# A change to a kernel

A Trainium2 kernel in raw Bass. Each change is traced through the code before it is run; then its result is given, and at the end why.

## The inputs

From the reference program:

~~~python
D_MODEL = 1024
BATCH = 1
SEQ = 1024
DEPTH = 1
GRID_W = 64
D_MIX = D_MODEL
GDN_WIDTH = D_MIX // 2
NA_WIDTH = D_MIX - GDN_WIDTH
GDN_HEAD_DIM = 128
GDN_HEADS = GDN_WIDTH // GDN_HEAD_DIM
NA_HEAD_DIM = 64
NA_HEADS = NA_WIDTH // NA_HEAD_DIM
CONV_WIDTH = 5
GDN_CHUNK = 64
GDN_CONV_CH = 3 * GDN_WIDTH
NA_WIN_R = 8
NA_WIN_C = 16
NA_QBLK_C = 16
NA_KSPAN_C = NA_QBLK_C + NA_WIN_C
D_FF = 4 * D_MODEL
DEEPNORM_ALPHA = (2 * DEPTH) ** 0.25
DEEPNORM_BETA = (8 * DEPTH) ** -0.25
LN_EPS = 1e-5
RMS_EPS = 1e-6
SPLIT_POINTS = (3 * GDN_WIDTH, 4 * GDN_WIDTH, 4 * GDN_WIDTH + 2 * GDN_HEADS, 4 * GDN_WIDTH + 4 * GDN_HEADS)
D_IN = 4 * GDN_WIDTH + 4 * GDN_HEADS + 3 * NA_WIDTH
_first_inputs = first_inputs
_narrow_inputs = first_inputs
HEAD_DIM = 64
N_HEADS = 8
N_KV_HEADS = 2
GQA_GROUP = N_HEADS // N_KV_HEADS
ATTN_WIDTH = N_HEADS * HEAD_DIM
KV_WIDTH = N_KV_HEADS * HEAD_DIM
CONV_WIDTH_2 = D_MODEL - ATTN_WIDTH
MIX_WIDTH = ATTN_WIDTH + CONV_WIDTH_2
WINDOW = 128
def setup_inputs(seed=0):
    out = dict(first_inputs(seed))
    for name, value in second_inputs(seed + 1).items():
        if name != "x":
            out[name + "_2"] = value
    for name, value in third_inputs(seed + 2).items():
        if name != "x":
            out[name + "_3"] = value
    return out
def setup_inputs(seed=0):
    import zlib
    import numpy as np
    out = dict(_drawn_inputs(seed))
    spreads = {}
    factors = {'meta_tokens_3': 5.038,
     'norm_mix_w_3': 3.19,
     'b_gate_3': 5.749,
     'gla_norm_w_3': 17.429,
     'norm_mlp_w_3': 8.0}
    for name, (base, spread) in spreads.items():
        noise = np.random.default_rng([zlib.crc32(name.encode()), seed]).standard_normal(out[name].shape)
        drawn = base * np.exp(spread * noise) if base else spread * noise
        out[name] = jnp.asarray(drawn.astype(out[name].dtype))
    for name, factor in factors.items():
        out[name] = (out[name] * factor).astype(out[name].dtype)
    return out
~~~

## The kernel

This version passes the check below. Parts that the changes do not touch are left out, as marked.

~~~python
from contextlib import ExitStack
import numpy as np
import concourse.bass as bass
from concourse import mybir
F32 = mybir.dt.float32
F32R = mybir.dt.float32r
I32 = mybir.dt.int32
ALU = mybir.AluOpType
ACT = mybir.ActivationFunctionType
AX = mybir.AxisListType
P = 128
D = 1024
DC = D // P
T = 1024
HALF = 512
TC = T // P
HB = HALF // P
# ... lines 18 to 20 left out
META = 16
W = META + HALF
# ... lines 23 to 29 left out
GRID = 64
# ... lines 31 to 50 left out
CONSTS = {}
_n = 0
for _name, _w in [("ident", 128), ("ones", 128), ("ones_half", 128), ("fold", 64)]:
    CONSTS[_name] = (_n, _w)
# ... lines 55 to 65 left out
    for name, (first, width) in CONSTS.items():
# ... lines 67 to 78 left out
def lay_gdn_levels():
    s = np.arange(P)
    out = np.zeros((P, 2, P), np.float32)
    for d in range(2):
        for l in range(GDN_LEVELS):
            b, n = 1 << l, GRID >> l
            first = P - (P >> l)
# ... lines 86 to 92 left out
def build_program(nc, g):
    ctx = ExitStack()
    with ctx:
        base = -(-nc.sbuf_base // 64) * 64
        end = nc.sbuf_usable_end // 64 * 64
        class Region:
            def __init__(self, start, stop):
                self.at, self.stop = start, stop
            def take(self, name, shape, dt=F32):
                size = -(-4 * int(np.prod(shape[1:])) // 32) * 32
                assert self.at + size <= self.stop, (name, self.at + size - self.stop)
                t = nc.alloc_sbuf_tensor_at(name, shape, dt, offset=self.at)
                self.at += size
                return t
# ... lines 107 to 110 left out
        def const(name):
            return consts[:, CONSTS[name][0]:CONSTS[name][0] + CONSTS[name][1]]
        keep = Region(base, end)
        x_at = keep.at
        xT = keep.take("xT", [P, DC, T])
        w_raw, w_lo, w_hi = [], [], []
        for z in range(SLOTS):
            w_lo.append(Region(keep.at, end).take(f"w_lo{z}", [P, UNIT], F32R))
# ... lines 119 to 124 stand in the diff
        a = keep.take("a", [P, 2, 2, DC, W], F32R)
        ops_end = keep.at
        a_half = (ops_end - arena) // 2
# ... lines 128 to 133 stand in the diff
        h_lo = mlp.take("h_lo", [P, RING, HALF], F32R)
        u_act = mlp.take("u_act", [P, 2, HALF])
        u_sq = mlp.take("u_sq", [P, 2, HALF])
        out_at = mlp.at
        ps = ctx.enter_context(nc.psum_tensor("ps", [P, 8, HALF], F32))
# ... lines 139 to 157 left out
        class Unit:
            def __init__(self, kind, src=None, half=0, j=0, gr=0, pool="bg", meta=False, gate=None):
                self.kind, self.src, self.half, self.j, self.gr, self.pool = kind, src, half, j, gr, pool
# ... lines 161 to 164 left out
        NV = 4
# ... lines 166 to 201 left out
        def split_dve(dve, u):
            dve.wait_ge(w_hi_done[u.z], u.turn + 1)
            nc.vector.tensor_tensor(w_lo[u.z][:, :], w_raw[u.z][:, :], w_hi[u.z][:, :].bitcast(F32),
                                    ALU.subtract).then_inc(w_split[u.z], 1)
# ... lines 206 to 289 left out
        def unit_dve(dve, u):
# ... lines 291 to 314 left out
            if u.kind == "out":
# ... lines 316 to 318 left out
                one = xT[:, u.j, u.half * HALF:(u.half + 1) * HALF]
# ... lines 320 to 330 left out
        def mix_split_dve(dve, h, src, turn, chunks):
            for c in chunks:
                dve.wait_ge(mix_hi[h], DC * turn + c + 1)
                nc.vector.tensor_tensor(a[:, h, 1, c, META:W], src[:, c, :], a[:, h, 0, c, META:W].bitcast(F32),
                                        ALU.subtract).then_inc(mix_ready[h], 1)
        def mix_gate(turn):
            return lambda pe, h, k: pe.wait_ge(mix_ready[h], DC * turn + k + 1)
        n_names = ["pre", "sum", "cen", "sq", "rs", "scaled", "hi", "split"]
        n_sem = [{name: sem(f"n_{name}{h}") for name in n_names} for h in range(2)]
        n_count = [{name: 0 for name in n_names} for h in range(2)]
        class Norm:
            def __init__(self, half, gamma, beta=None, eps="eps6", split=True, res=None, after=None, chained=False, scratch=None, first=False):
                self.half, self.gamma, self.beta, self.eps, self.split, self.res = half, gamma, beta, eps, split, res
                self.after, self.chained, self.x = after, chained, tokens(half)
                self.q = mixh if scratch is None else scratch
                self.rs = self.q[:, DC - 1, :]
# ... lines 347 to 353 stand in the diff
            def wait(self, eng, name, n):
                eng.wait_ge(self.s[name], self.at[name] + n)
            def gate(self):
                return lambda pe, h, k: pe.wait_ge(self.s["split"], self.at["split"] + k + 1)
        def sums(pe, m, bank):
            nc.tensor.matmul(ps[:, bank, :], const("ones"), m.q[:, 0, :], start=True, stop=True).then_inc(m.s["sum"], 1)
        def rstd_act(act, m, bank, nth):
            m.wait(act, "sum", nth)
            nc.scalar.activation(m.rs, ps[:, bank, :], ACT.Ln, bias=param(m.eps), scale=1.0 / D).then_inc(m.s["rs"], 1)
            m.wait(act, "rs", 1)
            nc.scalar.activation(m.rs, m.rs, ACT.Exp, scale=-0.5).then_inc(m.s["rs"], 1)
        def square_act(m, i):
            nc.scalar.activation(m.q[:, 4 * i:4 * i + 4, :], m.x[:, 4 * i:4 * i + 4, :], ACT.Square).then_inc(m.s["sq"], 1)
        def hi_act(act, m, c, src, bias):
            m.wait(act, "scaled", c + 1)
            if bias is None:
# ... lines 370 to 377 stand in the diff
            m.wait(dve, "pre", n + 1)
            nc.vector.tensor_tensor(m.q[:, 0, :], m.q[:, 0, :], m.q[:, 1, :], ALU.add).then_inc(m.s["pre"], 1)
        def scale_dve(m, c, out):
            nc.vector.scalar_tensor_tensor(out, m.x[:, c, :], param(m.gamma, c), m.rs, op0=ALU.mult, op1=ALU.mult)\
                .then_inc(m.s["scaled"], 1)
        LN_STEPS, RMS_STEPS = 8, 7
        def ln_pe(pe, m):
            yield
            m.wait(pe, "pre", 3)
# ... lines 387 to 394 stand in the diff
            yield
            yield
            m.wait(act, "cen", 1)
            square_act(m, 0)
            yield
# ... lines 400 to 413 left out
        def ln_dve(dve, m):
            m.start(dve)
            nc.vector.tensor_tensor(m.q[:, 0:4, :], m.x[:, 0:4, :], m.x[:, 4:8, :], ALU.add).then_inc(m.s["pre"], 1)
            fold_on_dve(dve, m, 1)
            yield
            m.wait(dve, "sum", 1)
            for i in range(2):
                part = m.x[:, 4 * i:4 * i + 4, :]
                nc.vector.scalar_tensor_tensor(part, ps[:, m.bank, :].unsqueeze(1).to_broadcast([P, 4, HALF]), -1.0 / D, part,
# ... lines 423 to 431 stand in the diff
                x = m.x[:, c, :]
                m.wait(dve, "hi", c + 1)
                nc.vector.scalar_tensor_tensor(a[:, m.half, 1, c, META:W], x, param(m.beta, c), a[:, m.half, 0, c, META:W].bitcast(F32),
                                               op0=ALU.add, op1=ALU.subtract).then_inc(m.s["split"], 1)
# ... lines 436 to 449 left out
                    low(c)
            yield
        RMS_PARTS = [(0, 3), (3, 6), (6, 8)]
        def rms_pe(pe, m):
# ... lines 454 to 461 stand in the diff
            m.start(act)
            square_act(m, 0)
            yield
            square_act(m, 1)
# ... lines 466 to 468 left out
            yield
            for c0, c1 in RMS_PARTS:
                for c in range(c0, c1) if m.split else ():
                    hi_act(act, m, c, m.q[:, c % 6, :], None)
# ... lines 473 to 482 stand in the diff
                m.wait(dve, "hi", c + 1)
                nc.vector.tensor_tensor(a[:, m.half, 1, c, META:W], m.q[:, c % 6, :], a[:, m.half, 0, c, META:W].bitcast(F32),
                                        ALU.subtract).then_inc(m.s["split"], 1)
            m.wait(dve, "rs", 2)
# ... lines 487 to 503 left out
        def last_pe(pe, m):
            for _ in range(3):
                yield
            m.wait(pe, "pre", 3)
            for i, c in enumerate([0, 6, 7]):
                if c >= 6:
                    m.wait(pe, "sq", c - 2)
                last = nc.tensor.matmul(ps[:, m.bank, :], const("ones"), m.q[:, c, :], start=(i == 0), stop=(i == 2))
            last.then_inc(m.s["sum"], 1)
            yield
        def last_act(act, m):
            for j in range(3):
                own_free(act, finals_of(m)[j])
                nc.scalar.activation(m.q[:, 2 * j:2 * j + 2, :], m.x[:, 2 * j:2 * j + 2, :], ACT.Square).then_inc(m.s["sq"], 1)
                if 2 * j < POOL_TILES:
                    m.wait(act, "sq", j + 1)
# ... lines 520 to 522 left out
            for c in (6, 7):
# ... lines 524 to 527 left out
                nc.scalar.activation(m.q[:, c, :], m.x[:, c, :], ACT.Square).then_inc(m.s["sq"], 1)
            m.wait(act, "sum", 1)
# ... lines 530 to 534 left out
        def last_fold_dve(dve, m):
            m.wait(dve, "pre", 2)
            nc.vector.tensor_tensor(m.q[:, 0, :], m.q[:, 0, :], m.q[:, 1, :], ALU.add).then_inc(m.s["pre"], 1)
        def last_dve(dve, m):
            yield
            for j in (1, 2):
                m.wait(dve, "sq", j + 1)
                if j == 2:
                    m.wait(dve, "pre", 1)
                nc.vector.tensor_tensor(m.q[:, 0:2, :], m.q[:, 0:2, :], m.q[:, 2 * j:2 * j + 2, :], ALU.add).then_inc(m.s["pre"], 1)
# ... lines 545 to 571 left out
        main = Region(mix_end, end)
# ... lines 573 to 579 left out
        staged_at = main.at
        staged = main.take("staged", [P, T])
        n_zq = [Region(staged_at + 2048 * i, end).take(f"n_zq{i}", [P, NP, P]) for i in range(2)]
        main_tail = Region(staged_at + 4096, end)
        o_part = Region(ops_end, mix_end)
# ... lines 585 to 587 left out
        g_sqh = Region(ops_end, mix_end).take("g_sqh", [P, T], F32R)
        g_sql = Region(ops_end + 4 * T, mix_end).take("g_sql", [P, T], F32R)
        first_rows = Region(ops_end + 8 * T, mix_end)
        g_row0 = [first_rows.take(f"g_row0{d}", [P, GH, P]) for d in range(2)]
        g_dec0 = [Region(ops_end + (4 + 2 * d) * T, mix_end).take(f"g_dec0{d}", [P, GH, P]) for d in range(2)]
        g_qk0 = [Region(ops_end + (12 + 2 * d) * T, mix_end).take(f"g_qk0{d}", [P, GH, P]) for d in range(2)]
        xs = Region(x_at, x_at + 4 * DC * T)
# ... lines 595 to 601 stand in the diff
        n_mask = xs2.take("n_mask", [P, GRID])
        G_LOG, G_CUM, G_TOT, G_BETA, G_NEGDEC, G_KDEC, G_LAST, G_TMP = range(8)
        G_CUMB, G_NCUM = G_TOT, G_TMP
        def gate(i):
            return g_gates[:, i].rearrange("p d c h -> p (d c h)")
        x_res = [sem(f"x_res{h}") for h in range(2)]
        g_names = ["tap", "silu", "sq", "sum", "ln", "rs", "norm", "tr", "vt"]
# ... lines 609 to 638 left out
        def nv1_pe(pe, u):
# ... lines 640 to 645 left out
            end = u.j == NV - 1
            for at, b in enumerate(NV_LAST if end else range(TC)):
                t0 = META + P * (b % HB)
# ... lines 649 to 661 left out
        def nv1_act(act):
            for at, b in enumerate(NV_LAST):
                if at < TC - 1:
                    act.wait_ge(nv_pe, at + 1)
# ... lines 666 to 677 left out
        def conv1_dve(dve, i):
# ... lines 679 to 684 left out
            for tap in range(NT):
                w = param("conv_w", NT * i + tap)
                if tap == 0:
                    ins = nc.vector.tensor_scalar(out[:, :], g_raw[:, 0:T], w, None, ALU.mult)
                else:
                    dve.wait_ge(gp["tap"], NT * i + tap)
                    ins = nc.vector.scalar_tensor_tensor(out[:, :], g_raw[:, tap:tap + T], w, out[:, :], op0=ALU.mult, op1=ALU.add)
                ins.then_inc(gp["tap"], 1)
# ... lines 693 to 780 left out
            nc.tensor.matmul(ps[:, 6, 0:64], const("ones"), gate(G_LOG), start=True, stop=True).then_inc(gg_sum, 1)
# ... lines 782 to 844 left out
        def front_pe(pe):
            a_half, b_half = ln_in
            def add(bank, tile, start, stop):
                return nc.tensor.matmul(ps[:, bank, :], const("ones"), tile, start=start, stop=stop)
            def squares(m, bank):
                for i in range(DC // 2):
                    m.wait(pe, "sq", i + 1)
                    for c in (2 * i, 2 * i + 1):
                        last = add(bank, m.q[:, c, :], c == 0, c == DC - 1)
                last.then_inc(m.s["sum"], 1)
# ... lines 855 to 886 left out
        def front_act(act):
            a_half, b_half = ln_in
            def squares(m):
                for i in range(DC // 2):
                    m.wait(act, "cen", i + 1)
                    two = slice(2 * i, 2 * i + 2)
                    nc.scalar.activation(m.q[:, two, :], m.x[:, two, :], ACT.Square).then_inc(m.s["sq"], 1)
# ... lines 894 to 928 left out
                nc.vector.tensor_tensor(b_half.q[:, i, :], b_half.x[:, 2 * i + 2, :], b_half.x[:, 2 * i + 3, :], ALU.add).then_inc(b_half.s["pre"], 1)
# ... lines 930 to 974 left out
        go = {name: sem(f"go_{name}") for name in ["sq", "sum", "ln", "rs", "norm", "end"]}
# ... lines 976 to 994 left out
        def four(t):
            return t.rearrange("p h x -> p (h x)")
# ... lines 997 to 1009 left out
        def quads(d):
            first = GRID * d + 32 * d
# ... lines 1012 to 1015 left out
        def lev_mask(l, d):
            n = GRID >> l
            first = P - (P >> l)
# ... lines 1019 to 1048 left out
        def exponents_act(act, n, d):
            for h in range(GH):
                t = (g_dec if n else g_dec0)[d][:, h, :]
                ins = nc.scalar.activation(t, t, ACT.Exp, bias=gcol(G_CUMB, n, d, h))
# ... lines 1053 to 1055 left out
        def factors_act(act, n, d):
            for h in range(GH):
                q = factors_of(n, d)[:, h, :]
                ins = nc.scalar.activation(q, q, ACT.Exp, bias=gcol(G_NCUM, n, d, h))
# ... lines 1060 to 1156 left out
        def gdn_act(act):
            for n, s in gdn_slots():
# ... lines 1159 to 1171 left out
                if s == 5 and n >= 0:
                    for d in range(2):
                        act.wait_ge(gs["qd"], once(n, d))
                        for h in range(GH):
                            ins = nc.scalar.activation(g_R[d][:, h, :], g_vt[:, chunk_of(n, d), h, :], ACT.Copy, scale=gcol(G_BETA, n, d, h))
# ... lines 1177 to 1179 left out
                if s == 10 and n >= 0:
                    for d in range(2):
                        act.wait_ge(gs["kt"], once(n, d))
                        for h in range(GH):
                            ins = nc.scalar.activation(g_kd[d][:, h, :], pbank(gbank(d, 0))[:, h, :], ACT.Copy, scale=gcol(G_KDEC, n, d, h))
# ... lines 1185 to 1198 left out
        def gdn_dve(dve):
# ... lines 1200 to 1202 left out
            for n, s in gdn_slots():
# ... lines 1204 to 1229 left out
                if 1 <= s <= 12 and s % 2 == 0 and n >= 0:
                    if l == NL - 1:
                        dve.wait_ge(gs["X"], upper(n, 1, l))
                    for d in range(2):
                        dve.wait_ge(gs["X"], upper(n, d, l))
                        for part, pairs in quarters(l) if l < NL - 1 else [(side(d), slice(0, 1))]:
                            block = halves(g_Dt[d][:, :, :], l, 1 - d)[part, :, pairs]
                            ins = nc.vector.tensor_tensor(block, block, halves(pbank(gbank(d, 2)), l, 1 - d)[part, :, pairs], ALU.subtract)
                        ins.then_inc(gs["Dt"], 1)
                if s in (2, 4) and 0 < n < TC:
# ... lines 1240 to 1242 left out
                    for h in range(GH):
                        ins = nc.vector.scalar_tensor_tensor(g_S[d][:, h, :], g_S[d][:, h, :], gcol(G_LAST, m, d, h),
                                                             pbank(gbank(d, 0))[:, h, :], op0=ALU.mult, op1=ALU.add)
                    ins.then_inc(gs["S"], 1)
                if s in (7, 9) and n > 0:
# ... lines 1248 to 1250 left out
                    for h in range(GH):
                        ins = nc.vector.scalar_tensor_tensor(g_R[d][:, h, :], pbank(gbank(d, 0))[:, h, :], gcol(G_NEGDEC, n, d, h),
# ... lines 1253 to 1268 left out
                nc.gpsimd.tensor_tensor(g_dec0[d][:, :, :], gmask(d, 2), rows_of(0, d), ALU.subtract).then_inc(gs["t1"], 1)
            for d in range(2):
                nc.gpsimd.tensor_tensor(g_qk0[d][:, :, :], rows_of(0, d), gmask(d, 1), ALU.add).then_inc(gs["t0"], 1)
# ... lines 1272 to 1283 left out
                        nc.gpsimd.tensor_tensor(g_dec[d][:, :, :], gmask(d, 2), rows_of(n + 1, d), ALU.subtract).then_inc(gs["t1"], 1)
                    for d in range(2):
                        nc.gpsimd.tensor_tensor(g_qk[d][:, (n + 1) % 2], rows_of(n + 1, d), gmask(d, 1), ALU.add).then_inc(gs["t0"], 1)
# ... lines 1287 to 1375 left out
        def na_act(act):
# ... lines 1377 to 1386 left out
            for i in range(GDN_STEPS):
                for k, p in na_rows(i):
# ... lines 1389 to 1402 left out
                    if p == 9:
                        act.wait_ge(na["av"], NP * k + NP)
                        nc.scalar.activation(n_zsq[:, :, :], out_heads(), ACT.Square).then_inc(na["sq"], 1)
# ... lines 1406 to 1424 left out
        def na_dve(dve):
            def biased(k, c):
# ... lines 1427 to 1429 left out
                for j, (t0, t1, _, dr) in enumerate(spans(k)):
                    bias = n_bias[:, c, dr:dr + (t1 - t0) // GRID, :].rearrange("p r x -> p (r x)")
                    ins = nc.vector.tensor_tensor_reduce(n_s[:, c, t0:t1], ps[:, score_bank(k, c), t0:t1], bias, 1.0, -3.0e38, op0=ALU.add, op1=ALU.max,
                                                         accum_out=n_small[:, N_MAX + j, c:c + 1])
                ins.then_inc(na["m"], 1)
            for i in range(GDN_STEPS):
                for k, p in na_rows(i):
# ... lines 1437 to 1447 left out
                    if p == 9:
                        dve.wait_ge(na["inv"], k + 1)
                        nc.vector.tensor_tensor(n_small[:, N_INV2, :], n_small[:, N_INV, :], n_small[:, N_INV, :], ALU.mult).then_inc(na_inv2, 1)
                        dve.wait_ge(na["sq"], k + 1)
# ... lines 1452 to 1466 left out
        OUT_FIRST = 14 * (TC // 2 + 1)
        def out_at_slot(n, s):
            pieces = []
            for i in range(IN_LOOP):
                at = 14 * n + s - OUT_FIRST - 7 * i
                if at == 5:
                    pieces.append(("sq", i))
                if at == 7:
                    pieces.append(("sum", i))
                if at == 8:
                    pieces.append(("norm", i))
            return pieces
        def squares(i):
            return g_vt[:, OUT_CHUNKS[i], :, :]
        def out_sq(act, i, done):
            act.wait_ge(gs["oe"], done)
            nc.scalar.activation(squares(i), g_o[:, :, toks(OUT_CHUNKS[i])], ACT.Square).then_inc(go["sq"], 1)
        def out_sum(pe, i, bank):
            pe.wait_ge(go["sq"], i + 1)
            nc.tensor.matmul(ps[:, bank, :], const("ones"), four(squares(i)), start=True, stop=True).then_inc(go["sum"], 1)
        def out_rs(act, i, bank):
            act.wait_ge(go["sum"], i + 1)
            nc.scalar.activation(four(squares(i)), ps[:, bank, :], ACT.Ln, bias=param("eps6"), scale=1.0 / P).then_inc(go["ln"], 1)
            act.wait_ge(go["ln"], i + 1)
            nc.scalar.activation(squares(i), squares(i), ACT.Exp, scale=-0.5).then_inc(go["rs"], 1)
        def out_norm(dve, i):
            part = g_o[:, :, toks(OUT_CHUNKS[i])]
            dve.wait_ge(go["rs"], i + 1)
            nc.vector.scalar_tensor_tensor(part, part, param("gdn_g"), squares(i), op0=ALU.mult, op1=ALU.mult).then_inc(go["norm"], 1)
            dve.wait_ge(go["norm"], i + 1)
            dve.wait_ge(z_in, 32 * (i // 2) + 32 if i < IN_LOOP else 16 * TC)
            nc.vector.tensor_tensor(part, part, g_qT[:, :, toks(OUT_CHUNKS[i])], ALU.mult).then_inc(go["end"], 1)
        def gout_pe(pe):
            for n, s in gdn_slots():
                for piece, i in out_at_slot(n, s):
                    if piece == "sum":
# ... lines 1503 to 1505 left out
        def gout_act(act):
            for n, s in gdn_slots():
                for piece, i in out_at_slot(n, s):
                    if piece == "sq":
                        out_sq(act, i, TC + 2 * (i // 2) + 2)
                    if piece == "sum":
# ... lines 1512 to 1532 left out
        def mix1_lo(dve, h, places):
            for i in places:
                c = MIX_ORDER[i]
                dve.wait_ge(mix_hi[h], i + 1)
                nc.vector.tensor_tensor(a[:, h, 1, c, META:W], mixT[:, c, h * HALF:(h + 1) * HALF], a[:, h, 0, c, META:W].bitcast(F32),
                                        ALU.subtract).then_inc(mix_ready[h], 1)
# ... lines 1539 to 1546 left out
        def end1_act(act):
# ... lines 1548 to 1553 left out
            act.wait_ge(go["end"], 6)
# ... lines 1555 to 1561 left out
        def late1_act(act):
# ... lines 1563 to 1569 left out
            act.wait_ge(go["end"], 8)
# ... lines 1571 to 1596 left out
        def bias_dve(dve):
            dve.wait_ge(stored, 16 * 2 * GH)
            for i in range(2):
                ins = nc.vector.memset(n_zq[i][:, :, :], 0.0)
# ... lines 1601 to 1657 left out
        CK, CC = 31, 4
# ... lines 1659 to 1679 left out
        c_w = [Region(arena + h * a_half, ops_end).take(f"c_sq{h}", [P, CC, HALF]) for h in range(2)]
# ... lines 1681 to 1684 left out
        (sq_sq, sq_raw, sq_sum, sq_ln, sq_rs, sq_done) = (sem(f"sq_{name}") for name in ["sq", "raw", "sum", "ln", "rs", "done"])
# ... lines 1686 to 1690 left out
        cn = {name: gp[old] for name, old in zip(cn_names, g_names)}
# ... lines 1692 to 1820 left out
        def swa_pe(pe, h):
            w = s_w[h]
            def turn(b, c):
                pe.wait_ge(sa["p"], sa0["p"] + HQ * b + 2 * c + 2)
                first = 1 if b == 0 else 0
# ... lines 1826 to 1830 left out
            def weigh(b, n, c):
                pe.wait_ge(sa["ptc"], sa0["ptc"] + 4 * b + c + 1)
                first = 1 if b == 0 else 0
# ... lines 1834 to 1920 left out
        def swa_dve(dve, h):
            w = s_w[h]
            sinks = param("sinks", 0, HQ)
            def outputs(b, n):
                dve.wait_ge(sa["o"], sa0["o"] + b + 1)
                nc.vector.tensor_tensor(mixh[:, 0:4, n * P:(n + 1) * P], ps[:, 7, :].rearrange("p (c x) -> p c x", c=4),
                                        param("attn_g", 0, 4).unsqueeze(2).to_broadcast([P, 4, P]), ALU.mult).then_inc(sa["end"], 1)
            for n in range(HB):
# ... lines 1929 to 1941 left out
                nc.vector.tensor_tensor(s_small[:, S_SINK, :], sinks, s_small[:, S_MAX, :], ALU.subtract).then_inc(sa["neg"], 1)
# ... lines 1943 to 1964 left out
                yield
            yield
            outputs(HB * h + HB - 1, HB - 1)
            yield
        CN_STEPS = 9
        def cnorm_pe(pe, h):
            def add(bank):
                nc.tensor.matmul(ps[:, bank, :], const("ones"), c_w[h][:, 0, :], start=True, stop=True).then_inc(cn["sum"], 1)
            yield
            pe.wait_ge(sa["sc"], sa0["sc"] + 4 * HB * (h + 1))
            pe.wait_ge(cn["pre"], cn0["pre"] + 6 * h + 2)
            add(5)
            yield
            yield
            pe.wait_ge(cn["pre"], cn0["pre"] + 6 * h + 4)
# ... lines 1980 to 1983 left out
            pe.wait_ge(cn["pre"], cn0["pre"] + 6 * h + 6)
# ... lines 1985 to 1987 left out
        def cnorm_act(act, h):
            y = mixh[:, CC:, :]
            def rstd(i):
                act.wait_ge(cn["sum"], cn0["sum"] + 3 * h + 2 + i)
                nc.scalar.activation(c_rs[h][:, :], ps[:, 6 - i, :], ACT.Ln, bias=param("eps6"), scale=1.0 / CW).then_inc(cn["ln"], 1)
                act.wait_ge(cn["ln"], cn0["ln"] + 2 * h + i + 1)
                nc.scalar.activation(c_rs[h][:, :], c_rs[h][:, :], ACT.Exp, scale=-0.5).then_inc(cn["rstd"], 1)
            yield
            yield
            act.wait_ge(cn["cen"], cn0["cen"] + h + 1)
            nc.scalar.activation(c_w[h][:, :, :], y, ACT.Square).then_inc(cn["sq"], 1)
# ... lines 1999 to 2001 left out
            for j in range(CC):
                act.wait_ge(cn["norm"], cn0["norm"] + CC * h + j + 1)
                nc.scalar.activation(y[:, j, :], y[:, j, :], ACT.Silu, bias=param("cln_b", j)).then_inc(cn["silu"], 1)
            act.preload_act_table_set(LOG_EXP)
            yield
            act.wait_ge(cn["silu"], cn0["silu"] + CC * h + CC)
            nc.scalar.activation(c_w[h][:, :, :], y, ACT.Square).then_inc(cn["sq"], 1)
            yield
            rstd(1)
            act.wait_ge(sa["end"], sa0["end"] + HB * (h + 1))
# ... lines 2012 to 2015 left out
            for j in range(CC):
                act.wait_ge(cn["end"], cn0["end"] + CC * h + j + 1)
                mix_split_act(act, h, mixh, [CC + j])
            yield
        def cnorm_dve(dve, h):
            y = mixh[:, CC:, :]
            def fold(n):
                nc.vector.tensor_tensor(c_w[h][:, 0:2, :], c_w[h][:, 0:2, :], c_w[h][:, 2:4, :], ALU.add).then_inc(cn["pre"], 1)
                fold_two(n)
            def fold_two(n):
                dve.wait_ge(cn["pre"], cn0["pre"] + 6 * h + 2 * n + 1)
                nc.vector.tensor_tensor(c_w[h][:, 0, :], c_w[h][:, 0, :], c_w[h][:, 1, :], ALU.add).then_inc(cn["pre"], 1)
            dve.wait_ge(c_tap, CC * CK * (h + 1))
            nc.vector.tensor_tensor(c_w[h][:, 0:2, :], y[:, 0:2, :], y[:, 2:4, :], ALU.add).then_inc(cn["pre"], 1)
            fold_two(0)
            yield
            dve.wait_ge(cn["sum"], cn0["sum"] + 3 * h + 1)
            nc.vector.scalar_tensor_tensor(y, ps[:, 5, :].unsqueeze(1).to_broadcast([P, CC, HALF]), -1.0 / CW, y,
                                           op0=ALU.mult, op1=ALU.add).then_inc(cn["cen"], 1)
            yield
            dve.wait_ge(cn["sq"], cn0["sq"] + 2 * h + 1)
# ... lines 2037 to 2039 left out
            dve.wait_ge(cn["rstd"], cn0["rstd"] + 2 * h + 1)
            for j in range(CC):
                nc.vector.scalar_tensor_tensor(y[:, j, :], y[:, j, :], param("cln_g", j), c_rs[h][:, :], op0=ALU.mult, op1=ALU.mult)\
                    .then_inc(cn["norm"], 1)
            yield
            dve.wait_ge(cn["sq"], cn0["sq"] + 2 * h + 2)
            fold(2)
            yield
            dve.wait_ge(cn["rstd"], cn0["rstd"] + 2 * h + 2)
            for j in range(CC):
                nc.vector.scalar_tensor_tensor(y[:, j, :], y[:, j, :], param("cout_g", j), c_rs[h][:, :], op0=ALU.mult, op1=ALU.mult)\
                    .then_inc(cn["end"], 1)
# ... lines 2052 to 2056 left out
        LP, LK, LV = 2, 64, P
# ... lines 2058 to 2063 left out
        l_b = lop.take("l_b", [P, LP, W])
# ... lines 2065 to 2073 left out
        L_LAST, L_WAIT = range(2)
# ... lines 2075 to 2077 left out
        first = Region(vt_at, lop.stop)
        metaT = first.take("metaT", [P, DC, META])
        m_sq = first.take("m_sq", [P, DC, META])
# ... lines 2081 to 2083 left out
        l_t = Region(ops_end, mix_end).take("l_t", [P, LP, W])
        l_a = Region(out_at + 4 * LP * HALF, end).take("l_a", [P, LP, W])
        def gla_tiles(h):
            r = Region(arena + h * a_half, arena + (h + 1) * a_half)
            pair = lambda name, shape: [r.take(f"l_{name}{h}{i}", shape) for i in range(2)]
            w = {"sq": r.take(f"l_sq{h}", [P, GH, HALF]), "rs": r.take(f"l_rs{h}", [P, GH, HALF]), "of": r.take(f"l_of{h}", [P, GH, HALF])}
            r.at = arena + h * a_half
# ... lines 2091 to 2094 left out
        l_w = [gla_tiles(h) for h in range(2)]
# ... lines 2096 to 2099 left out
        gl_names = ["diff", "neg", "kdiff", "exp", "eb", "last", "ke", "lq", "lk", "lA", "pred", "qd", "ked", "tr", "ketc", "out", "osc", "su", "end",
                    "sq", "sum", "ln", "rs", "norm", "mixed"]
# ... lines 2102 to 2104 left out
        gl_old += [(na[name], ROWS) for name in ("neg", "inv", "sq", "ss", "z", "f", "of")]
# ... lines 2106 to 2108 left out
        def gla_pool(pool):
            pool.wait_ge(sa["end"], sa0["end"] + 2 * HB)
            pool.wait_ge(c_tap, 2 * CC * CK)
            nc.gpsimd.dma_start(metaT[:, :, :], g["meta"]).then_inc(l_in, 16)
            nc.gpsimd.dma_start(l_wg[:, :], g["w_gate"]).then_inc(l_in, 16)
            nc.gpsimd.dma_start(l_mask[:, :, :], g["gla_consts"]).then_inc(l_in, 16)
        META_STEPS = 4
        def meta_pe(pe):
            yield
            pe.wait_ge(meta, 1)
            for c in range(DC):
                last = nc.tensor.matmul(ps[:, 6, 0:META], const("ones"), m_sq[:, c, :], start=(c == 0), stop=(c == DC - 1))
            last.then_inc(meta, 1)
            for _ in range(3):
                yield
        def meta_act(act):
            act.wait_ge(l_in, 48)
            nc.scalar.activation(m_sq[:, :, :], metaT[:, :, :], ACT.Square).then_inc(meta, 1)
            yield
            act.wait_ge(meta, 2)
# ... lines 2129 to 2136 left out
        def meta_dve(dve):
# ... lines 2138 to 2146 left out
            nc.vector.tensor_tensor(a[:, 0, 1, :, 0:META], m_y[:, :, :], a[:, 0, 0, :, 0:META].bitcast(F32), ALU.subtract).then_inc(meta, 1)
# ... lines 2148 to 2164 left out
        def wg3_act(act, u):
            nc.scalar.activation(view3(u, l_t[:, u.j, :]), unit_out(u), ACT.Identity, bias=param("b_gate", u.j)).then_inc(bank_free(u), 1)
# ... lines 2167 to 2191 left out
        def b3_dve(dve, u):
            unit_done(dve, u)
            y = mixh[:, CC + u.j, :]
            dve.wait_ge(k_tap, SK * (CC * u.half + u.j) + SK)
# ... lines 2196 to 2212 left out
        def vt3_act(act, u):
            if u.j == 0:
                for e in bs3[u.half]:
                    own_free(act, e)
                act.wait_ge(l_scan, 2 * u.half + 2)
# ... lines 2218 to 2221 left out
        def k3_act(act, u):
            if u.j == 0:
                act.wait_ge(l_scan, 2 * u.half + 2)
# ... lines 2225 to 2246 left out
        def gate3_dve(dve, h):
# ... lines 2248 to 2250 left out
            nc.vector.scalar_tensor_tensor(l_a[:, :, s], l_t[:, :, s], -1.0, l_t[:, :, s], op0=ALU.mult, op1=ALU.min).then_inc(l_gate, 1)
            yield
            yield
            dve.wait_ge(l_gate, 4 * h + 3)
            nc.vector.scalar_tensor_tensor(l_t[:, :, s], l_t[:, :, s], 0.0, l_a[:, :, s], op0=ALU.min, op1=ALU.subtract).then_inc(l_gate, 1)
            yield
            dve.wait_ge(l_gate, 4 * h + 4)
            spans = [(META + c * P, META + (c + 1) * P) for c in range(HB)]
            for j in range(LP):
                for t0, t1 in ([(0, META)] if h == 0 else []) + spans:
                    ins = nc.vector.tensor_tensor_scan(l_b[:, j, t0:t1], const("ones")[:, 0:t1 - t0], l_t[:, j, t0:t1], 0.0,
                                                       ALU.mult, ALU.add)
                ins.then_inc(l_scan, 1)
            yield
        STATE_STEPS = 4
        def state_pe(pe):
            yield
            yield
            pe.wait_ge(l_meta, 3)
            for e in g3s[0][GH - 2:]:
                own_free(pe, e)
            for j in range(LP):
                last = nc.tensor.transpose(ps[0:META, 7, j * P:(j + 1) * P], l_w[0]["ke"][:, j, 0:META], const("ident"))
# ... lines 2274 to 2276 left out
            for j in range(LP):
                last = nc.tensor.matmul(ps[:, 6, j * 256:(j + 1) * 256], l_w[0]["ket"][0:META, j, :], l_vm[:, j * 256:(j + 1) * 256],
# ... lines 2279 to 2281 left out
        def state_act(act):
            ke, ket = l_w[0]["ke"], l_w[0]["ket"]
# ... lines 2284 to 2291 left out
        def state_dve(dve):
# ... lines 2293 to 2295 left out
            nc.vector.tensor_tensor(ke[:, :, 0:META], l_b[:, :, META - 1:META].to_broadcast([P, LP, META]), l_b[:, :, 0:META],
                                    ALU.subtract).then_inc(l_meta, 1)
# ... lines 2298 to 2303 left out
            for j in range(LP):
                for i in range(2):
                    rows = slice(LK * i, LK * i + LK)
                    ins = nc.vector.tensor_copy(l_S[rows, j, :], ps[rows, 6, j * 256 + i * LV:j * 256 + (i + 1) * LV])
            ins.then_inc(l_meta, 1)
# ... lines 2309 to 2320 left out
        def gla_pe(pe, h):
            w = l_w[h]
            def level(n, c, l):
# ... lines 2324 to 2330 left out
                if l == 1 and n:
                    pe.wait_ge(gl["end"], gl0["end"] + n)
# ... lines 2333 to 2337 left out
            def output(n, c):
                pe.wait_ge(gl["pred"], gl0["pred"] + each(n, LL + 1, LL))
                pe.wait_ge(gl["qd"], gl0["qd"] + each(n))
                if n:
                    pe.wait_ge(gl["end"], gl0["end"] + n)
# ... lines 2343 to 2375 left out
        def gla_act(act, h):
            w = l_w[h]
            for c in range(HB):
                n = HB * h + c
                tok = slice(META + c * P, META + (c + 1) * P)
                for t in range(GLA_PERIOD):
# ... lines 2382 to 2385 left out
                    if t == 1:
                        if n:
                            act.wait_ge(gl["end"], gl0["end"] + n)
# ... lines 2389 to 2398 left out
        def gla_dve(dve, h):
            w = l_w[h]
            scale = float(LK) ** -0.5
            def finish(n, c):
# ... lines 2403 to 2406 left out
                for j in range(LP):
                    for i in range(2):
                        rows = slice(LK * i, LK * i + LK)
                        ins = nc.vector.scalar_tensor_tensor(l_S[rows, j, :], l_S[rows, j, :], l_small[rows, L_LAST, j:j + 1],
                                                             ps[rows, 6 + j, i * LV:(i + 1) * LV], op0=ALU.mult, op1=ALU.add)
                ins.then_inc(gl["end"], 1)
            def away(n, b, l):
# ... lines 2414 to 2419 left out
                for j in range(LP):
                    view = b[:, j, :].rearrange("p (n x) -> p n x", x=2 * m)
                    r = view[:, :, m - 1:m].to_broadcast([P, P // (2 * m), 2 * m])
                    ins = nc.vector.tensor_tensor(e[:, j, :].rearrange("p (n x) -> p n x", x=2 * m), view, r, ALU.subtract)
                ins.then_inc(gl["diff"], 1)
# ... lines 2425 to 2443 left out
            for c in range(HB):
# ... lines 2445 to 2447 left out
                for t in range(GLA_PERIOD):
                    if t == 0:
# ... lines 2450 to 2457 left out
                        nc.vector.tensor_tensor(w["ke"][:, :, :], b[:, :, P - 1:P].to_broadcast([P, LP, P]), b, ALU.subtract)\
# ... lines 2459 to 2474 left out
            finish(HB * h + HB - 1, HB - 1)
            yield
        LO_STEPS = 5
        def lnorm_pe(pe, h):
            yield
            pe.wait_ge(gl["sq"], gl0["sq"] + 2 * h + 2)
            for i in range(GH):
                last = nc.tensor.matmul(ps[:, 4 + i, :], const("ones"), l_w[h]["sq"][:, i, :], start=True, stop=True)
            last.then_inc(gl["sum"], 1)
            for _ in range(4):
                yield
        def lnorm_act(act, h):
            w = l_w[h]
            act.wait_ge(gl["end"], gl0["end"] + HB * h + HB)
            for i in range(2):
                nc.scalar.activation(w["sq"][:, 2 * i:2 * i + 2, :], w["of"][:, 2 * i:2 * i + 2, :], ACT.Square).then_inc(gl["sq"], 1)
            yield
            act.wait_ge(gl["sum"], gl0["sum"] + h + 1)
# ... lines 2493 to 2505 left out
        def lnorm_dve(dve, h):
            w = l_w[h]
# ... lines 2508 to 2625 left out
        def norm_segment(key, m, bank=4):
# ... lines 2627 to 2751 left out
        last = [(u, ()) for u in mlp3[1]]
# ... lines 2753 to 2881 left out
def kernel(**inputs):
# ... lines 2883 to 2901 left out
    def first(w):
# ... lines 2903 to 2911 left out
    def paired(v):
        v = np.asarray(v)
        first = v[:512].reshape((2, 4, 64) + v.shape[1:]).swapaxes(0, 1).reshape(v[:512].shape)
        return np.concatenate([first, v[512:]], 0)
    def third(w):
        q, kk, v, gg, r, b, c, x = np.split(np.asarray(w), np.cumsum([256, 256, 512, 512, 16, 512, 512]), 1)
        one = lambda t, j: t[:, j * P:(j + 1) * P]
        parts = [np.pad(r, ((0, 0), (0, P - 16)))]
# ... lines 2920 to 2966 left out
~~~

## The check

Each version is built for the chip and then run in the instruction-level simulator with its race detector on. The run must end, and the outputs must be finite and agree with the reference within bounds. A version can fail by a data race, a semaphore race, a deadlock, NaN or inf, wrong values, a read of memory that it has not written, or a refusal by the build. The simulator fills memory that was never written with NaN and refuses most reads of bytes that still belong to an earlier tile. The race detector takes semaphore waits and drains, with what follows from them, as order. Queue order serves between TensorE's matmuls and transposes, except in the row-tile case below; on another engine it does not order a compute instruction's write after an earlier compute instruction's read, whatever the distance. It also counts as data races, when nothing orders them, two engines on one PSUM bank and 32-partition quadrant, reads included; two matmuls from different row tiles of one tiling mode into one bank and quadrant; and two Pool instructions in which different Q7 cores both read or both write the same 16 partitions, the cores being counted from each operand's start partition. A wait on an engine's compute instruction covers its earlier compute instructions. Most reads of SBUF or PSUM bytes last written under another tensor's name are refused, padding included.

## Change 1, to the kernel above

~~~diff
--- before.py
+++ after.py
@@ -119,6 +119,7 @@
             w_raw.append(keep.take(f"w_raw{z}", [P, UNIT]))
             w_hi.append(keep.take(f"w_hi{z}", [P, UNIT], F32R))
         params = keep.take("params", [P, NPARAM])
+        ones_r = Region(keep.at + 4 * CONSTS["ones"][0], end).take("ones_r", [P, P], F32R)
         consts = keep.take("consts", [P, NCONST])
         resb = keep.take("resb", [P, 2, DC])
         arena = keep.at
@@ -128,6 +129,7 @@
         mix_end = ops_end + DC * T * 4
         mixT = Region(ops_end, mix_end).take("mixT", [P, DC, T])
         mlp = Region(ops_end, end)
+        mixh_r = Region(mlp.at, end).take("mixh_r", [P, DC, HALF], F32R)
         mixh = mlp.take("mixh", [P, DC, HALF])
         norm_b = Region(mlp.at, end).take("norm_b", [P, DC, HALF])
         h_hi = mlp.take("h_hi", [P, RING, HALF], F32R)
@@ -347,7 +349,7 @@
                 self.s, c = n_sem[half], n_count[half]
                 self.at = dict(c)
                 shift = beta is not None
-                pre, parts = (3 * half, DC // 2) if first else (6 if shift else 3, 2)
+                pre, parts = (3 * half, DC // 2) if first else (9 if shift else 6, 2)
                 for name, n in [("pre", pre), ("sum", 2 if shift else 1), ("cen", parts if shift else 0), ("sq", parts),
                                 ("rs", 2), ("scaled", DC), ("hi", DC if split or shift else 0), ("split", DC if split else 0)]:
                     c[name] += n
@@ -370,8 +372,23 @@
                 nc.scalar.activation(a[:, m.half, 0, c, META:W], src, ACT.Copy).then_inc(m.s["hi"], 1)
             else:
                 nc.scalar.activation(a[:, m.half, 0, c, META:W], src, ACT.Identity, bias=bias).then_inc(m.s["hi"], 1)
-        def fold_dve(m):
-            nc.vector.tensor_tensor(m.q[:, 0:4, :], m.q[:, 0:4, :], m.q[:, 4:8, :], ALU.add).then_inc(m.s["pre"], 1)
+        def fold_squares_dve(dve, m, n):
+            for i in range(2):
+                m.wait(dve, "sq", i + 1)
+                nc.vector.tensor_tensor(m.q[:, 4 * i:4 * i + 2, :], m.q[:, 4 * i:4 * i + 2, :], m.q[:, 4 * i + 2:4 * i + 4, :], ALU.add)\
+                    .then_inc(m.s["pre"], 1)
+            m.wait(dve, "pre", n + 2)
+            nc.vector.tensor_tensor(m.q[:, 0:2, :], m.q[:, 0:2, :], m.q[:, 4:6, :], ALU.add).then_inc(m.s["pre"], 1)
+        def two_parts_dve(dve, m, n):
+            m.wait(dve, "pre", n)
+            nc.vector.tensor_tensor(mixh_r[:, 2, :], m.q[:, 0, :], m.q[:, 1, :], ALU.add).then_inc(m.s["pre"], 1)
+            m.wait(dve, "pre", n + 1)
+            nc.vector.tensor_tensor(m.q[:, 0, :], m.q[:, 0, :], mixh_r[:, 2, :].bitcast(F32), ALU.subtract).then_inc(m.s["pre"], 1)
+            m.wait(dve, "pre", n + 2)
+            nc.vector.tensor_tensor(mixh_r[:, 3, :], m.q[:, 0, :], m.q[:, 1, :], ALU.add).then_inc(m.s["pre"], 1)
+        def sums_of_parts(m, bank):
+            nc.tensor.matmul(ps[:, bank, :], ones_r[:, :], mixh_r[:, 2, :], start=True, stop=False)
+            nc.tensor.matmul(ps[:, bank, :], ones_r[:, :], mixh_r[:, 3, :], start=False, stop=True).then_inc(m.s["sum"], 1)
         def fold_on_dve(dve, m, n):
             m.wait(dve, "pre", n)
             nc.vector.tensor_tensor(m.q[:, 0:2, :], m.q[:, 0:2, :], m.q[:, 2:4, :], ALU.add).then_inc(m.s["pre"], 1)
@@ -387,8 +404,8 @@
             sums(pe, m, m.bank)
             for _ in range(3):
                 yield
-            m.wait(pe, "pre", 6)
-            sums(pe, m, m.bank + 1)
+            m.wait(pe, "pre", 9)
+            sums_of_parts(m, m.bank + 1)
             for _ in range(4):
                 yield
         def ln_act(act, m):
@@ -423,9 +440,8 @@
                                                op0=ALU.mult, op1=ALU.add).then_inc(m.s["cen"], 1)
             yield
             yield
-            m.wait(dve, "sq", 2)
-            fold_dve(m)
-            fold_on_dve(dve, m, 4)
+            fold_squares_dve(dve, m, 3)
+            two_parts_dve(dve, m, 6)
             yield
             yield
             def low(c):
@@ -454,8 +470,8 @@
             yield
             yield
             yield
-            m.wait(pe, "pre", 3)
-            sums(pe, m, m.bank)
+            m.wait(pe, "pre", 6)
+            sums_of_parts(m, m.bank)
             for _ in range(4):
                 yield
         def rms_act(act, m):
@@ -473,10 +489,9 @@
                 yield
         def rms_dve(dve, m):
             yield
-            m.wait(dve, "sq", 2)
-            fold_dve(m)
-            yield
-            fold_on_dve(dve, m, 1)
+            fold_squares_dve(dve, m, 0)
+            yield
+            two_parts_dve(dve, m, 3)
             yield
             yield
             def low(c):
@@ -595,7 +610,6 @@
         g_raw = xs.take("g_raw", [P, T + 4])
         g_act = [[xs.take(f"g_act{i}{j}", [P, T]) for j in range(3)] for i in range(2)]
         g_bytok = xs.take("g_bytok", [2 * TC * GH, P])
-        ones_r = xs.take("ones_r", [P, P], F32R)
         xs2 = Region(x_at, x_at + 4 * DC * T)
         n_k = xs2.take("n_k", [P, NP, T])
         n_bias = xs2.take("n_bias", [P, NP, 2 * KR - 1, GRID])
~~~

### Trace

1. Hunks in order.
- Line 119: `ones_r` becomes a [P, P] F32R tensor at `keep.at + 4 * CONSTS["ones"][0]`, taken just before `consts`, so it covers the "ones" columns of `consts`.
- Line 128: `mixh_r`, F32R, covers the bytes of `mixh`.
- Norm: the "pre" budget goes from 6/3 to 9/6.
- `fold_dve` goes; `fold_squares_dve`, `two_parts_dve` and `sums_of_parts` arrive, using m.q chunks 0..7, `mixh_r` chunks 2 and 3, and semaphores sq, pre and sum.
- `ln_pe`: wait 9, bank `m.bank + 1`. `ln_dve`: the new folds.
- `rms_pe`: wait 6, bank `m.bank`. `rms_dve`: the new folds.
- Line 595: `ones_r` leaves the `xs` region.

2. Do the "pre" counts agree? For LN, the first add gives 1 and `fold_on_dve(dve, m, 1)` gives 2 and 3. `fold_squares_dve(dve, m, 3)` gives 4 and 5, waits 3 + 2 = 5, then gives 6. `two_parts_dve(dve, m, 6)` waits 6, gives 7, waits 7, gives 8, waits 8, gives 9. PE waits 9 and the budget is 9. For RMS, the folds give 1 and 2, wait 2, give 3; the parts wait 3, 4, 5 and end at 6. PE waits 6 and the budget is 6. Both agree.

3. The last norm increments "pre" three times (j = 1, 2 in `last_dve`, once in `last_fold_dve`), and `last_pe` waits 3, but a non-first RMS Norm now reserves 6. Could a later Norm on that half wait too high? It is the closing norm, so the printed lines show no Norm constructed on those semaphores after it. `first` norms keep `3 * half` and 4 parts. No hang follows from these counts.

4. Is each fold ordered on DVE? Fold i = 0 waits sq 1 and reads chunks 0:4, written by `square_act(m, 0)`. Fold i = 1 waits sq 2 and touches chunks 4:8. Fold 0 may run while ACT squares 4:8, which are separate bytes. The third add reads chunks 0:2 and 4:6 after pre n + 2, which covers both folds. The write of `mixh_r[:, 2, :]` overwrites chunk 2, whose last reader is fold 0, and `m.wait(dve, "pre", n)` covers it. Chunk 3 is written after pre n + 2, and the same fold was its last reader. The subtraction rewrites `m.q[:, 0, :]` after pre n + 1, so the first part's read of chunk 0 is finished. All are ordered by waits.

5. In LN, the first sum on PE reads m.q[:, 0, :]; the squares overwrite it. DVE waits "sum" 1 before the centring, and ACT waits "cen" 1 before squaring. Ordered.

6. Are the bytes of `mixh` under the right name later? Chunks 2 and 3 are last written as `mixh_r`. In RMS, `low` reads `m.q[:, c % 6, :]`, where the scale result is put first, under m.q. That write comes after `m.wait(dve, "rs", 2)`, and rs follows sum, hence both PE reads of `mixh_r`. In LN the normalised values sit in m.x and only chunk 7 carries rs. The next norm squares or adds into m.q before reading it. This alias closes.

7. If m.q were `norm_b`, `mixh_r` would still point into `mixh`. The Norm objects are constructed in lines left out. The printed front uses its own `squares`, so nothing printed sends a `norm_b` norm through `two_parts_dve`.

8. Operands: DVE writes F32R and reads it through `.bitcast(F32)`, as `w_hi` and `w_lo` are handled. The matmul takes F32R on both sides with N = 512, one bank. `start=True, stop=False` then `start=False, stop=True` is one accumulation group on PE. The Trainium skill says that the first matmul of a group clears the has_written bits and the next adds. Legal. The low part carries what the rounded high part loses, so accuracy is not endangered.

9. Space: `ones_r` and `mixh_r` come from throwaway Regions, so no cursor moves, and `xs` gets 512 bytes per partition back. No limit is approached.

10. Who writes `ones_r`? Before the change it lay after `g_bytok` in `xs`, a region holding x earlier, so the passing version needed a write under the name `ones_r` before any matmul could use it. The diff removes no such write and adds none. The writing line is left out.

11. Take the case that this write remains and runs. It now lands on the "ones" columns of `consts`. Values stay 1.0, but the bytes are then last written as `ones_r`. Later reads go by `const("ones")`, which is a slice of `consts`: `nc.tensor.matmul(ps[:, 6, 0:64], const("ones"), gate(G_LOG), ...)`, `out_sum`, `cnorm_pe`, `meta_pe`, `lnorm_pe`, and the LN sum `sums`. The check refuses most reads of bytes last written under another tensor's name. Nothing printed rewrites `consts` between.

12. Take the other case, that no write under `ones_r` runs before the reads. Then `sums_of_parts` reads `ones_r[:, :]` over bytes that the constants' load wrote as `consts`. The same rule refuses that read. To satisfy both names, writes would have to alternate between `ones_r` and `consts` before each user; in `ln_pe` alone, `sums` uses `const("ones")` and then `sums_of_parts` uses `ones_r`, with no write of either between them in the printed body. One of the two reads must meet the wrong name.

13. Could a race come ahead of it? If the hidden write is by another engine, it now overwrites ones that earlier PE matmuls read. Those front matmuls precede the reuse of x's space, and the hidden line's waits cannot be seen, so a race is possible but not shown. The pre-existing reads of `const("ones")` on DVE in `gate3_dve` come far later.

14. Ranking: the pipeline of folds, the counts and the `mixh_r` alias hold. The two names over the ones columns cannot both be read, on any schedule, whichever way the hidden write runs. A race of the hidden write against early ones reads is only possible. The forecast is a refused read of bytes belonging to another tensor's name.

Verdict before the run: it reads memory that it has not written, or goes out of bounds (chance of passing: 12 in 100).

### Result

The version read memory that it had not written, or went out of bounds.

~~~text
RuntimeError: Attempt to read data for sbuf tensor consts_64 (id: 21) accessed memory that's potentially conflicting with
  - ones_r_63 (line 104, 
~~~

## Trying a fix

Steps 11 and 14 found it: `consts_64` is the refused read and `ones_r_63` the conflicting tensor; the cut message gives line 104, `take`'s allocation. The repair restores `ones_r` to `xs` and copies ones into free `mixh_r` chunk 4 per norm, needing no more space.

~~~diff
--- before.py
+++ after.py
@@ -120,5 +120,4 @@
             w_hi.append(keep.take(f"w_hi{z}", [P, UNIT], F32R))
         params = keep.take("params", [P, NPARAM])
-        ones_r = Region(keep.at + 4 * CONSTS["ones"][0], end).take("ones_r", [P, P], F32R)
         consts = keep.take("consts", [P, NCONST])
         resb = keep.take("resb", [P, 2, DC])
@@ -382,4 +381,5 @@
         def two_parts_dve(dve, m, n):
             m.wait(dve, "pre", n)
+            nc.vector.tensor_copy(mixh_r[:, 4, 0:P], const("ones"))
             nc.vector.tensor_tensor(mixh_r[:, 2, :], m.q[:, 0, :], m.q[:, 1, :], ALU.add).then_inc(m.s["pre"], 1)
             m.wait(dve, "pre", n + 1)
@@ -388,6 +388,6 @@
             nc.vector.tensor_tensor(mixh_r[:, 3, :], m.q[:, 0, :], m.q[:, 1, :], ALU.add).then_inc(m.s["pre"], 1)
         def sums_of_parts(m, bank):
-            nc.tensor.matmul(ps[:, bank, :], ones_r[:, :], mixh_r[:, 2, :], start=True, stop=False)
-            nc.tensor.matmul(ps[:, bank, :], ones_r[:, :], mixh_r[:, 3, :], start=False, stop=True).then_inc(m.s["sum"], 1)
+            nc.tensor.matmul(ps[:, bank, :], mixh_r[:, 4, 0:P], mixh_r[:, 2, :], start=True, stop=False)
+            nc.tensor.matmul(ps[:, bank, :], mixh_r[:, 4, 0:P], mixh_r[:, 3, :], start=False, stop=True).then_inc(m.s["sum"], 1)
         def fold_on_dve(dve, m, n):
             m.wait(dve, "pre", n)
@@ -611,4 +611,5 @@
         g_act = [[xs.take(f"g_act{i}{j}", [P, T]) for j in range(3)] for i in range(2)]
         g_bytok = xs.take("g_bytok", [2 * TC * GH, P])
+        ones_r = xs.take("ones_r", [P, P], F32R)
         xs2 = Region(x_at, x_at + 4 * DC * T)
         n_k = xs2.take("n_k", [P, NP, T])
~~~

`consts` keeps one name throughout. Before the copy, `m.wait(dve, "pre", n)` covers the last read of chunk 4; the later increments that PE waits for cover the copy, and no count changes. RMS rewrites chunk 4 only after both matmuls, through "sum" and "rs". The remaining risk lies in left-out norms that might use `norm_b` as scratch, and in a left-out writer of `mixh` that the first fault hid. Both seem less likely than a pass. Chance of passing: 77 in 100.

The patched version passed the check.

The run confirms in the simulator, not on a chip, that the patched version passes. The patch cures the fault: no tensor shares the bytes of `consts`, and the F32R sums of two parts stay. It gives up the single ones operand, at the price of one copy in each norm that goes through `two_parts_dve`. That RMS rewrites chunk 4 after both matmuls rests partly on left-out lines. No run tested the hunks alone.

## Why change 1 failed

The check's rule decides: most reads of bytes last written under another tensor's name are refused, even where the values are equal. Before the change `ones_r` had bytes of its own in `xs`, so its left-out write never touched `consts`, and every `const("ones")` read met the constants' own write. Which read met the refusal first is not named. A chip has no tensor names, so if the left-out write puts ones there and races with no read, only the checker objects over these bytes (not run on a chip).

The trace in hindsight. Step 11 decided it. It rested on the left-out write, and the message settles that: the bytes count as `ones_r`'s, so step 12's other case did not occur. Step 11's list of later reads depends on where that write stands; for the `gate(G_LOG)` matmul the printed lines do not show it. Step 14's "cannot both be read, on any schedule" is too strong: a `const("ones")` read that comes before the `ones_r` write is allowed. Recounted: pre ends at 9 for LN and 6 for RMS, as step 2 says, and the patched version leaves these counts alone, since its copy has no increment. Step 3's claim that no later Norm follows on those semaphores rests on left-out lines, as does step 7. Step 13's possible race was not reported; the patched version removes the overlap on which it rested.

To carry over. When a tensor is moved onto the bytes of an existing one, list every read under either name and check that the last write before it to those bytes was under the same name; equal values do not satisfy a check that tracks names.
